# A change to a kernel

A Trainium2 kernel in Tile. Each change is traced through the code before it is run; then its result is given, and at the end why.

## The inputs

From the reference program:

~~~python
D_MODEL = 1024
BATCH = 1
SEQ = 1024
DEPTH = 2
N_MIXERS = 2
NORM_EPS = 1e-5
DILATED_GROUPS = ((128, 1), (512, 4), (2048, 16))
N_GROUPS = len(DILATED_GROUPS)
ATTN_HEADS = 8
HEAD_DIM = D_MODEL // ATTN_HEADS
ATTN_WIDTH = ATTN_HEADS * HEAD_DIM
ATTN_IN = N_GROUPS * 3 * ATTN_WIDTH
ATTN_BLOCK = 128
ROPE_THETA = 10000.0
GLA_HEADS = 4
GLA_KEY_DIM = D_MODEL // 2
GLA_VAL_DIM = D_MODEL
GLA_DK = GLA_KEY_DIM // GLA_HEADS
GLA_DV = GLA_VAL_DIM // GLA_HEADS
GLA_GATE_RANK = 16
GLA_GATE_NORMALIZER = 16.0
GLA_CHUNK = 64
GLA_IN = 2 * GLA_KEY_DIM + 2 * GLA_VAL_DIM + GLA_GATE_RANK
D_FF = 4 * D_MODEL
kernel_name = "hybrid_dilated_attn_gla_sqrelu"
_drawn_inputs = setup_inputs
def setup_inputs(seed: int = 0) -> dict:
    key = jax.random.key(seed)
    ks = jax.random.split(key, 16)
    n_attn = (DEPTH + 1) // N_MIXERS
    n_gla = DEPTH // N_MIXERS
    def w(k, shape, fan_in):
        return jax.random.normal(k, shape, jnp.float32) * (fan_in ** -0.5)
    def gain(k, shape):
        return 1.0 + 0.02 * jax.random.normal(k, shape, jnp.float32)
    return {
        "x": jax.random.normal(ks[0], (BATCH, SEQ, D_MODEL), jnp.float32),
        "norm_mix_w": gain(ks[1], (DEPTH, D_MODEL)),
        "norm_mlp_w": gain(ks[2], (DEPTH, D_MODEL)),
        "final_norm_w": gain(ks[3], (D_MODEL,)),
        "attn_w_in": w(ks[4], (n_attn, D_MODEL, ATTN_IN), D_MODEL),
        "attn_w_out": w(ks[5], (n_attn, ATTN_WIDTH, D_MODEL), ATTN_WIDTH),
        "gla_w_in": w(ks[6], (n_gla, D_MODEL, GLA_IN), D_MODEL),
        "gla_w_gate_up": w(ks[7], (n_gla, GLA_GATE_RANK, GLA_KEY_DIM), GLA_GATE_RANK),
        "gla_b_gate": 0.02 * jax.random.normal(ks[8], (n_gla, GLA_KEY_DIM), jnp.float32),
        "gla_norm_w": gain(ks[9], (n_gla, GLA_DV)),
        "gla_w_out": w(ks[10], (n_gla, GLA_VAL_DIM, D_MODEL), GLA_VAL_DIM),
        "mlp_w_up": w(ks[11], (DEPTH, D_MODEL, D_FF), D_MODEL),
        "mlp_w_down": w(ks[12], (DEPTH, D_FF, D_MODEL), D_FF),
    }
def setup_inputs(seed=0):
    import zlib
    import numpy as np
    out = dict(_drawn_inputs(seed))
    spreads = {}
    factors = {'norm_mix_w': 2.924,
     'final_norm_w': 9.054,
     'gla_b_gate': 8.0,
     'gla_norm_w': 20.291,
     'norm_mlp_w': 2.728}
    for name, (base, spread) in spreads.items():
        noise = np.random.default_rng([zlib.crc32(name.encode()), seed]).standard_normal(out[name].shape)
        drawn = base * np.exp(spread * noise) if base else spread * noise
        out[name] = __import__('jax').numpy.asarray(drawn.astype(out[name].dtype))
    for name, factor in factors.items():
        out[name] = (out[name] * factor).astype(out[name].dtype)
    return out
~~~

## The kernel

This version passes the check below. Parts that the changes do not touch are left out, as marked.

~~~python
import math
from collections import deque
from contextlib import ExitStack
import concourse.bass as bass
import concourse.tile as tile
from concourse import mybir
from concourse._compat import with_exitstack
F32 = mybir.dt.float32
F32R = mybir.dt.float32r
BF16 = mybir.dt.bfloat16
U32 = mybir.dt.uint32
AF = mybir.ActivationFunctionType
# ... lines 13 to 18 left out
S = 1024
NB = S // P
# ... lines 21 to 36 left out
def hybrid_trunk(ctx, tc, x, norm_mix, norm_mlp, norm_fin, a_in, a_out, g_in, g_up, g_b, g_nw,
# ... lines 38 to 61 left out
    def later(n, fn):
        timed.append((now[0] + n, fn))
# ... lines 64 to 70 left out
    def tick():
# ... lines 72 to 76 left out
        W.pump()
# ... lines 78 to 88 left out
    class Weights:
        def __init__(self):
# ... lines 91 to 96 left out
            self.limit = 5
# ... lines 98 to 131 left out
                    act.activation(both[:, :, 2 * RANK * i:2 * RANK * i + 2 * RANK], both[:, :, :2 * RANK], AF.Copy)
            self.parts[n] = (hi, lo)
        def pump(self):
            while self.ndma < min(self.nprep + RAW, len(self.slots)):
                self.dma()
            n = min(2, len(self.slots) - self.nprep, self.limit - self.nprep + self.freed)
            if n == 2:
                self.prep(dve)
            if n > 0:
                self.prep(self.second)
        def take(self, n):
            while self.nprep < self.used + n:
                self.prep(dve)
            got = [self.parts.pop(i) for i in range(self.used, self.used + n)]
            self.used += n
            return got
        def free(self, n):
            self.freed += n
    W = Weights()
    def cols(w, c0, n, k0=0, nk=KT):
        return w.rearrange("(kt p) c -> p kt c", p=P)[:, k0:k0 + nk, c0:c0 + n]
    def add_two(w, c0, c1):
        W.add(cols(w, c0, 128))
        W.add(cols(w, c1, 128))
    def add_rows(w, k0, by=None):
        for k in range(2):
            W.add(w[P * (k0 + k):P * (k0 + k + 1), :], by and by(k0 + k))
    a_in, a_out, g_in, g_out = a_in[0], a_out[0], g_in[0], g_out[0]
    def plan_gla():
        W.add(cols(g_in, 3072, RANK))
        for h in range(GH):
            add_two(g_in, 512 + DK * h, DK * h)
        for k in range(0, KT, 2):
            add_rows(g_out, k, lambda kt: gnw[:, kt % 2:kt % 2 + 1])
    ident = cst.tile([P, P], F32, name="ident")
    masks = cst.tile([P, 384], F32, name="masks")
    def load_norm_w(row):
        t = k4([P, D], F32, "wbc")
        sp.dma_start(t, bass.AP(tensor=row.tensor, offset=row.offset, ap=[[0, P], [1, D]]))
        return t
    def mm3(ps, sh, sl, mh, ml, start, stop):
        pe.matmul(ps, sh, mh, start=start, stop=False)
        pe.matmul(ps, sh, ml, start=False, stop=False)
        pe.matmul(ps, sl, mh, start=False, stop=stop)
    def split(hi, lo, src, on_act=True):
        if on_act:
            act.activation(hi, src, AF.Copy)
        else:
            dve.tensor_copy(hi, src)
        dve.tensor_tensor(lo, src, hi.bitcast(F32), op=OP.subtract)
    def rstd_of(ss, n, scale):
        v = sm([P, n], "v")
        y = sm([P, n], "y")
        t = sm([P, n], "t")
        dve.tensor_scalar(v, ss, scale, EPS, op0=OP.mult, op1=OP.add)
        act.activation(t, v, AF.Ln)
        act.activation(y, t, AF.Exp, scale=-0.5)
        dve.tensor_tensor(t, y, y, op=OP.mult)
        dve.tensor_tensor(t, t, v, op=OP.mult)
        dve.tensor_scalar(t, t, -0.5, 1.5, op0=OP.mult, op1=OP.add)
        dve.tensor_tensor(y, y, t, op=OP.mult)
        return y
    def row_rstd(rows):
        n = len(rows)
        ss = sm([P, n], "ss")
        for i, r in enumerate(rows):
            junk = t2([P, D], BF16, "junk")
            act.activation(junk, r, AF.Square, accum_out=ss[:, i:i + 1])
        return rstd_of(ss, n, 1.0 / D)
    def norm_scale(rows, wbc, order=(0, 512), step=512, y=None):
        y = row_rstd(rows) if y is None else y
        xn = [k4([P, D], F32, "xn") for _ in rows]
        for c in order:
            sl = slice(c, c + step)
            for i, r in enumerate(rows):
                dve.scalar_tensor_tensor(xn[i][:, sl], r[:, sl], y[:, i:i + 1], wbc[:, sl], op0=OP.mult, op1=OP.mult)
        return xn
    def transpose_pair(src, hi, lo):
        ps = bank("pT").rearrange("p (k t) -> p k t", k=2)
        for k in range(2):
# ... lines 212 to 218 stand in the diff
            mm3(ps, w[0][:, kt, :], w[1][:, kt, :], a, b, kt == 0, kt == KT - 1)
            if kt == 3:
                tick()
            if more and kt == 1 and steps:
# ... lines 223 to 228 stand in the diff
        def __init__(self, hi, lo):
            self.hi, self.lo = hi, lo
        @staticmethod
        def at(tiles, k):
            n = 4 // len(tiles)
            return tiles[k // n][:, k % n, :]
        def parts(self, k):
            return self.at(self.hi, k), self.at(self.lo, k)
    def pieces(c, *sets):
        n = max(len(s) for s in sets)
        sl = slice(256 * c, 256 * c + 256)
        for j in range(n):
            yield tuple(s[j][:, :, sl] if len(s) == n else s[0][:, 2 * j:2 * j + 2, sl] for s in sets)
    class Halves:
        def __init__(self, xs, wbc, up, spill):
            self.xs, self.wbc, self.up, self.spill = xs, wbc, up, spill
            self.xn, self.y = {}, {}
            one = lambda name, dt: [h8([P, 4, 512], dt, name)]
            self.one = one
            self.two = lambda name, dt: [k4([P, 2, 512], dt, name) for _ in range(2)]
            self.a = {}
        def rstd(self, p):
            self.y[p] = row_rstd([self.xs[p][:, 0, :], self.xs[p][:, 1, :]])
        def norm(self, p, order=(0, 512), step=512):
            self.xn[p] = norm_scale([self.xs[p][:, 0, :], self.xs[p][:, 1, :]], self.wbc, order, step,
                                    self.y.pop(p, None))
            if self.spill is not None:
                sp.dma_start(self.spill[256 * p:256 * p + 256, :].rearrange("(i p) d -> p i d", p=P), self.xs[p])
        def turn(self, p, pairs=(0, 2, 1, 3)):
            if p % 2 == 0 and (p // 2, 0) not in self.a:
                for k in range(2):
                    self.a[p // 2, k] = self.one("a", F32)
            xn = self.xn[p]
            for kp in pairs:
                ps = bank("pT").rearrange("p (k t) -> p k t", k=2)
                for k in range(2):
                    for i in range(2):
                        c = 256 * kp + 128 * k
                        pe.transpose(ps[:, k, 128 * i:128 * i + 128], xn[i][:, c:c + 128], ident)
                dst = self.a[p // 2, kp // 2][0]
                act.activation(dst[:, 2 * (kp % 2):2 * (kp % 2) + 2, 256 * (p % 2):256 * (p % 2) + 256], ps, AF.Copy)
        def split(self, name, src, c, hi, lo):
            h = self.up.h
            if name not in h:
                h[name] = Split(hi(name + "h", F32R), lo(name + "l", F32R))
            s = h[name]
            for x, t in pieces(c, src, s.hi):
                act.activation(t, x, AF.Copy)
            for x, t, r in pieces(c, src, s.hi, s.lo):
                dve.tensor_tensor(r, x, t.bitcast(F32), op=OP.subtract)
        def combine(self, c, to, x, y, op):
            for t, u, v in pieces(c, to, x, y):
                dve.tensor_tensor(t, u, v, op=op)
        def cut(self, name, c):
            a = self.a
            src = {"a11": a.get((0, 0)), "a12": a.get((0, 1)), "a22": a.get((1, 1)),
                   "s1": getattr(self, "s1", None), "s2": getattr(self, "s2", None),
                   "s3": a.get((0, 0)), "s4": a.get((0, 1)), "a21": a.get((1, 0))}[name]
            small = name in ("s2", "s3", "s4")
            self.split(name, src, c, self.two if small and self.up.small else self.one, self.two if small else self.one)
        def sum3(self):
            a = self.a
            for c in range(2):
                self.combine(c, a[0, 0], a[0, 0], a[1, 0], OP.subtract)
        def sum4(self):
            a = self.a
            for c in range(2):
                self.combine(c, a[0, 1], a[0, 1], self.s2, OP.subtract)
        def sum1(self, c):
            if c == 0:
                self.s1, self.s2 = self.two("s1", F32), self.two("s2", F32)
            self.combine(c, self.s1, self.a[1, 0], self.a[1, 1], OP.add)
        def sum2(self, c):
            self.combine(c, self.s2, self.s1, self.a[0, 0], OP.subtract)
        def middle(self, tb):
            if tb == 3:
                self.turn(0)
            elif tb == 4:
                self.split("a11", self.a[0, 0], 0, self.one, self.one)
                self.split("a12", self.a[0, 1], 0, self.one, self.one)
# ... lines 309 to 335 left out
        def finish(self):
# ... lines 337 to 343 left out
            up.done(0, P1)
# ... lines 345 to 355 left out
            up.done(1, P1)
# ... lines 357 to 361 left out
            up.done(2, P1)
# ... lines 363 to 369 left out
            up.done(3, P1)
# ... lines 371 to 375 left out
            up.done(0, P6)
# ... lines 377 to 382 left out
            up.done(1, P6)
# ... lines 384 to 388 left out
            up.done(0, P7)
# ... lines 390 to 397 left out
            up.done(1, P7)
# ... lines 399 to 405 left out
            up.done(2, P6)
# ... lines 407 to 413 left out
            up.sums(0)
# ... lines 415 to 417 left out
    class Up:
# ... lines 419 to 489 left out
        def product(self, p, s, ks=range(4)):
            w = self.part[p]
            if s == 6:
                wh, wl = w["d"][:, 0], w["d"][:, 1]
            else:
                wh, wl = (t[:, s % 2] for t in w["aabbgg"[s]])
            h = self.h[self.OPERANDS[s]]
            st = self.st.setdefault(p, {})
            b = "XYXVXZV"[s]
            first = s in (0, 1, 3, 5)
            if first and ks[0] == 0:
                st[b] = bank("p" + b)
            for k in ks:
                xh, xl = h.parts(k)
                for n, (u, v) in enumerate(((wh, xh), (wh, xl), (wl, xh))):
                    pe.matmul(st[b], u[:, k, :], v, start=first and k + n == 0, stop=k == 3 and n == 2,
                              skip_group_check=True)
# ... lines 507 to 513 left out
        def done(self, p, s):
# ... lines 515 to 555 left out
        def sums(self, p):
            st = self.st.pop(p)
            c11, c12, rb = st["c11"], st["c12"], st["rb"]
            s = k4([P, 2, 512], F32, "s12")
            dve.tensor_tensor(s[:, 0, :], rb[:, 0, :], rb[:, 1, :], op=OP.add)
            dve.tensor_tensor(s[:, 1, :], s[:, 0, :], c11, op=OP.subtract)
            self.store(p, 3, s)
            u = k4([P, 2, 512], F32, "s34")
            dve.tensor_tensor(u[:, 0, :], c11, rb[:, 0, :], op=OP.subtract)
            dve.tensor_tensor(u[:, 1, :], c12, s[:, 1, :], op=OP.subtract)
            self.store(p, 5, u)
        def run(self, tail):
# ... lines 568 to 570 left out
            self.done(2, 4)
            self.stage(3, 3)
            self.done(1, 6)
# ... lines 574 to 580 left out
            self.done(3, 2)
            self.squared(2, 5)
            self.add(2, 6)
            self.sums(1)
# ... lines 585 to 589 left out
            self.done(3, 4)
# ... lines 591 to 595 left out
            self.sums(2)
# ... lines 597 to 601 left out
            for p in range(4, NP):
                for s in range(7):
                    self.product(p, s)
                    if s == 0:
# ... lines 606 to 608 left out
                        else:
                            self.done(p, 0)
                    if (p, s) == (4, 1):
                        self.squared(p - 1, 6)
                    if s == 1:
                        self.sums(p - 1)
# ... lines 615 to 617 left out
                    elif s > 0 and (p, s) != (4, 1):
                        self.done(p, s - 1)
# ... lines 620 to 625 left out
        def end(self):
            self.done(NP - 1, 6)
            self.sums(NP - 1)
# ... lines 629 to 637 left out
    class Values:
# ... lines 639 to 698 left out
        def product(self, n, blocks=range(4)):
            g, q, m = self.place(n)
            s = "BABABAB"[q]
            fresh = q in (0, 1, 2, 6)
            if fresh and m == 0 and blocks[0] == 0:
                self.acc[s] = [bank("p" + s) for _ in range(4)]
            th, tl = self.cut[n]
            for k in range(2):
                sh, sl = self.h[ORDER[q]].parts(2 * m + k)
                for t in blocks:
                    c = slice(128 * t, 128 * t + 128)
                    for v, (a, b) in enumerate(((sh, th), (sh, tl), (sl, th))):
                        pe.matmul(self.acc[s][t], a[:, c], b[:, k, :], start=fresh and m + k + v == 0,
                                  stop=m == 1 and k == 1 and v == 2, skip_group_check=True)
# ... lines 713 to 728 left out
        def sums(self, n):
            g, q, m = self.place(n)
            if q == 0 and g and m == 0:
                for t in range(4):
                    self.add("c21", "B", t, g - 1)
            for t in (2 * m, 2 * m + 1):
                if q == 1:
                    self.copy("c11", "B", t, g)
                elif q == 2:
                    self.add("c11", "A", t, g)
                elif q == 3:
                    self.copy("c22", "B", t, g)
                elif q == 4:
                    self.copy("c12", "A", t, g)
                elif q == 5:
                    self.add("c12", "B", t, g)
                elif q == 6:
                    self.copy("c21", "A", t, g)
                    self.add("c22", "A", t, g)
        def step(self, n):
            self.sums(n)
# ... lines 750 to 808 left out
    def load_values(g, h):
        v = k4([P, NB, HD], F32, "v")
# ... lines 811 to 891 left out
    class Heads(Up):
        SLOTS = (0, 1, 3, 2, 6, 4, 5)
        flat = HEADS * NG
        def __init__(self, h):
# ... lines 896 to 898 left out
            self.w = a_in.rearrange("(kt p) (b c) -> p kt b c", p=P, c=AW)
# ... lines 900 to 1010 left out
    def merges(h, done):
# ... lines 1012 to 1016 left out
        def finish(half):
            done(h, half, merge(rows.pop(half), *part.pop(half)))
# ... lines 1019 to 1061 left out
        for half in range(2):
# ... lines 1063 to 1073 left out
    for p in range(NB // 2):
# ... lines 1075 to 1118 left out
    vals.sums(2)
    hs.sum1(1)
    hs.cut("s1", 1)
    vals.sums(3)
# ... lines 1123 to 1133 left out
    vals.sums(4)
    vals.sums(5)
# ... lines 1136 to 1145 left out
    for n in range(6, 8):
        vals.sums(n)
# ... lines 1148 to 1157 left out
    for n in range(8, vals.STEPS):
# ... lines 1159 to 1171 left out
        vals.sums(n)
# ... lines 1173 to 1177 left out
    class Turned:
# ... lines 1179 to 1182 left out
        def load_x(self, tb):
            if tb < NB and tb not in self.loaded:
# ... lines 1185 to 1188 left out
        def turn(self, p):
            if self.n == p < 4:
                self.n += 1
                t = self.o[p]
                for kp in range(2):
                    transpose_pair(lambda k, i: t[:, i, 256 * kp + 128 * k:256 * kp + 128 * k + 128],
                                   self.t[0][kp][:, :, 256 * p:256 * p + 256], self.t[1][kp][:, :, 256 * p:256 * p + 256])
    ol = []
    turned = Turned(ol, x[0])
    for p in range(heads.count):
        h, g = divmod(p, NG)
        if g == 1 and h:
            plan_merges(h - 1, 14 * p)
        if p == heads.count - 1:
            for k in range(0, KT, 2):
                add_rows(a_out, k)
            c = 14 * p
            at(c + 3, lambda: (ol.extend(ahead_h8(0)), W.dma(), W.dma()), 0)
            at(c + 4, lambda: (W.dma(), W.dma()), 0)
            for t in (6, 8, 9, 10):
                at(c + t, lambda: W.prep(dve), 7)
            at(c + 8, lambda: turned.turn(0), 7)
            at(c + 9, lambda: (turned.load_x(0), turned.load_x(1)))
            at(c + 11, lambda: turned.turn(1), 7)
            at(c + 17, lambda: ol.extend(ahead_h8(1)), 9)
        heads.run_head(p)
    def drain_to(mark):
        while mark not in reached:
            steps.popleft()()
            now[0] += 1
            run_due()
    def tail():
        c = clock[0]
        heads.follow(heads.count - 1, c, ((6, 7, 8, 9), (9, 10, 11, 12), (11, 12, 13, 14)))
        load, start, finish = merges(HEADS - 1, merged)
        rows = {}
        for _ in range(3):
            advance()
        def early(half):
            t = rows[half] = h8([P, 4, 512], F32, "ol2")
            sp.dma_start(t[:, :, 0:384], oscr[512 * half:512 * half + 512, 512:896].rearrange("(b p) c -> p b c", p=P))
        at(c + 7, lambda: early(0))
        at(c + 16, lambda: early(1))
        for i, (half, h) in enumerate(((0, 4), (0, 5), (0, 6), (1, 4), (1, 5), (1, 6))):
            at(c + (13 + 3 * i if half == 0 else 21 + i), lambda half=half, h=h: t_head(h, half, rows[half][:, :, HD * (h - 4):HD * (h - 4) + HD]))
        at(c + 15, lambda: (load(0), load(1)), 9)
        at(c + 20, lambda: start(0))
        at(c + 21, lambda: finish(0))
        at(c + 22, lambda: start(1))
        at(c + 23, lambda: finish(1))
        steps.extend([advance] * 40)
    tail()
    def out_proj(layer, wbc_row, o, up):
        oT, xs, load_x = o.t, o.xs, o.load_x
        load_x(0)
        load_x(1)
        rate[0] = 2 - layer
        W.limit = 4
        o.turn(0)
        w = W.take(4)
        def add_block(tb, lhs, w, n, quiet=False):
            last = tb == NB - 1 and n == 1
            ps = bank("pd")
            for k in range(4):
                a, b = lhs(k)
                wh, wl = w[k]
                mm3(ps, a, b, wh[:, 512 * n:512 * n + 512], wl[:, 512 * n:512 * n + 512], k == 0, k == 3)
                if last:
                    W.free(1)
            xx = xs[tb // 2][:, tb % 2, 512 * n:512 * n + 512]
            dve.tensor_tensor(xx, ps, xx, op=OP.add)
            if quiet:
                W.pump()
            else:
                tick()
        for tb in range(NB):
            if tb % 2 == 0:
                o.turn(tb // 2 + 1)
                if layer and tb < 4:
                    o.o.append(ahead_k4(tb // 2 + 2))
# ... lines 1269 to 1274 stand in the diff
        W.limit = 5
        w = W.take(4)
        wbc = load_norm_w(wbc_row)
        st = Halves(xs, wbc, up, xmid)
        for tb in range(NB):
            if tb == 2:
                drain_to((layer, 1))
            for n in range(2):
                if n:
                    st.middle(tb)
                add_block(tb, lambda k: tuple(t[:, k % 2, 128 * (tb % 4):128 * (tb % 4) + 128]
                                              for t in oT1[tb // 4, k // 2]), w, n)
            st.after(tb)
        oT1.clear()
        rate[0] = 1
        st.finish()
    class Down:
        def __init__(self, i, next_norm, spill):
            self.w = m_down[i].rearrange("(m j k p) c -> m k p j c", j=2, k=2, p=P)
            self.next_norm, self.spill = next_norm, spill
            self.sin, self.raw, self.cut = {}, {}, {}
            self.br, self.tc, self.xs = [], [], [None] * 4
            self.acc = {}
            self.fin = {}
        def fetch(self, n):
            if n < 56:
                q, m = divmod(n, 8)
                t = self.sin[n] = k4([P, 2, 512], F32, "sin")
                sp.dma_start(t, acts[m][KEEP.index(ORDER[q])].rearrange("j p c -> p j c"))
        def load(self, n):
            if n >= 56:
                return
            q, m = divmod(n, 8)
            if q == 5:
                return
            k, c = ((1, 0), (0, 0), (0, 1), (1, 1), (1, 1), None, (1, 0))[q]
            if q in (1, 2):
                kept = self.br if q == 1 else self.tc
                if m % 2 == 0:
                    kept.append(h8([P, 4, 512], F32, "kept"))
                t = kept[m // 2][:, 2 * (m % 2):2 * (m % 2) + 2, :]
            else:
                t = self.raw[n] = k4([P, 2, 512], F32, "raw")
            sp.dma_start(t, self.w[m, k][:, :, 512 * c:512 * c + 512])
        def prep(self, n):
            if n >= 56:
                return
            q, m = divmod(n, 8)
            kept = lambda x: x[m // 2][:, 2 * (m % 2):2 * (m % 2) + 2, :]
            sub = lambda o, a, b: dve.tensor_tensor(o, a, b, op=OP.subtract)
            if q in (0, 4):
                t = self.raw.pop(n)
            elif q == 1:
                t = kept(self.br)
            elif q == 2:
                t = kept(self.tc)
                sub(t, t, kept(self.br))
            elif q == 3:
                t = kept(self.tc)
                sub(t, self.raw.pop(n), t)
            elif q == 5:
                t = kept(self.br)
                sub(t, kept(self.tc), t)
            else:
                t = self.raw.pop(n)
                sub(t, t, kept(self.tc))
            got = []
            for src in (self.sin.pop(n), t):
                hi, lo = k4([P, 2, 512], F32R, "dh"), k4([P, 2, 512], F32R, "dl")
                split(hi, lo, src)
                got += [hi, lo]
            self.cut[n] = got
        def product(self, n, blocks=range(4)):
            q, m = divmod(n, 8)
            s = "BABABAB"[q]
            fresh = q in (0, 1, 2, 6)
            if fresh and m == 0:
                self.acc[s] = [bank("p" + s) for _ in range(4)]
            sh, sl, th, tl = self.cut[n]
            for k in range(2):
                for t in blocks:
                    c = slice(128 * t, 128 * t + 128)
                    for v, (a, b) in enumerate(((sh, th), (sh, tl), (sl, th))):
                        pe.matmul(self.acc[s][t], a[:, k, c], b[:, k, :], start=fresh and m + k + v == 0,
                                  stop=m == 7 and k == 1 and v == 2, skip_group_check=True)
# ... lines 1360 to 1412 left out
                y = row_rstd([self.rows(tb)])
                dve.scalar_tensor_tensor(o, self.rows(tb), y[:, 0:1], self.wbc, op0=OP.mult, op1=OP.mult)
                sp.dma_start(out[0, 128 * tb:128 * tb + 128, :], o)
            elif n >= 52:
                ss = sm([P, 2, 2], "ss")
                for t in (2 * (n - 52), 2 * (n - 52) + 1):
                    self.fin[t] = (ss, k4([P, D], F32, "fin"))
                    self.half_out(t, 1)
        def between(self, t):
            hs, mixed = self.hs, self.mixed
            if t == 0:
                mixed.rounded(0)
                hs.cut("a12", 0)
                mixed.remain(0)
            elif t == 1:
                hs.rstd(2)
                hs.cut("a12", 1)
                mixed.prep(1)
            elif t == 2:
                hs.norm(2)
                hs.cut("a11", 0)
            else:
                hs.rstd(3)
                hs.cut("a11", 1)
                hs.norm(3)
                mixed.prep(2)
        def half_out(self, t, n):
            ss, o = self.fin[t]
            sl = slice(512 * n, 512 * n + 512)
            r = self.rows(4 + t)[:, sl]
            junk = t2([P, 512], F32, "junk")
            act.activation(junk, r, AF.Square, accum_out=ss[:, t % 2, n:n + 1])
            dve.tensor_tensor(o[:, sl], r, self.wbc[:, sl], op=OP.mult)
        def run_end(self):
            for t in range(4):
                self.product(54, [t])
                self.product(55, [t])
                self.add("B", 1, t, 0)
                if self.spill is not None:
                    self.between(t)
                    continue
                self.half_out(t, 0)
                if t % 2 == 0:
                    continue
                ss, _ = self.fin[t]
                v = sm([P, 2], "v")
                dve.tensor_tensor(v, ss[:, :, 0], ss[:, :, 1], op=OP.add)
                y = rstd_of(v, 2, 1.0 / D)
                for u in (t - 1, t):
                    _, o = self.fin.pop(u)
                    dst = out[0, 512 + 128 * u:640 + 128 * u, :]
                    k = u % 2
                    act.activation(o[:, :512], o[:, :512], AF.Copy, scale=y[:, k:k + 1])
                    sp.dma_start(dst[:, :512], o[:, :512])
                    dve.tensor_scalar(o[:, 512:], o[:, 512:], y[:, k:k + 1], None, op0=OP.mult)
                    sp.dma_start(dst[:, 512:], o[:, 512:])
    def mlp(i, up, next_norm, spill):
        d = Down(i, next_norm, spill)
        up.run(d.early)
        up.end()
        d.run()
        d.run_end()
        return d
    up = Up(0)
    out_proj(0, norm_mlp[0], turned, up)
    down = mlp(0, up, norm_mix[1], xscr)
    gc = r6([P, 1158], "gc")
    gup, reset, gnw = gc[:6 * RANK, 0:512], gc[:, 512:1024], gc[:, 1156:1158]
    gm, bgate = gc[:, 1024:1152].bitcast(U32), gc[:, 1152:1156]
    sp.dma_start(gm, gmask)
    sp.dma_start(bgate, g_b[0].rearrange("(h p) -> p h", p=P))
    for i in range(6):
        sp.dma_start(gup[RANK * i:RANK * i + RANK, :], g_up[0])
    sp.dma_start(gnw, g_nw[0].rearrange("(j p) -> p j", p=P))
    pool.memset(reset, 1.0)
    pool.memset(reset.rearrange("p (c s) -> p c s", s=CH)[:, :, 0:1], 0.0)
    def gla_values():
        hs, m = down.hs, down.mixed
        m.product(0)
        hs.turn(2)
# ... lines 1493 to 1500 stand in the diff
        m.sums(2)
        m.product(2)
        m.prep(4)
        hs.sum1(1)
        hs.cut("s1", 1)
        m.load(6)
        m.sums(3)
        m.product(3)
        m.prep(5)
        for c in range(2):
            hs.sum2(c)
        hs.cut("s2", 0)
        m.load(7)
        m.total(6)
        for n in range(4, m.STEPS):
# ... lines 1516 to 1523 stand in the diff
            if n == 4:
                m.load(9)
            m.product(n)
            if n == 4:
                hs.sum4()
                hs.cut("s4", 0)
            elif n == 5:
                hs.cut("s4", 1)
                hs.sum3()
                hs.cut("s3", 0)
            elif n == 6:
                hs.cut("s3", 1)
                hs.cut("a22", 0)
            elif n == 7:
                hs.cut("a22", 1)
            if n != 13:
                m.logs()
                if n >= 7:
                    m.begin()
            if n + 3 < m.STEPS:
                m.total(n + 3)
            if n == 22:
                plan_gla()
                W.limit = 3
            if n in (20, 21):
                hs.cut("a21", n - 20)
            if n >= 24:
                W.pump()
        for t in range(4):
            m.add("c21", "B", t, 1)
        return [[m.h["a11"], m.h["a12"]], [m.h["a21"], m.h["a22"]]]
    def load_head(scr, h, name):
        t = h8([P, NB, DV], F32, name)
        sp.dma_start(t, scr.rearrange("(b p) c -> p b c", p=P)[:, :, DV * h:DV * h + DV])
        return t
    def gla_unit(h, V, G, q_m, k_m, q_s, kd, dec):
        st = {}
        def a_step(j):
            ps = bank("pA").rearrange("p (b c) -> p b c", c=P)
            for i in range(4):
                b = 4 * j + i
                pe.matmul(ps[:, i, :], k_m[:, b, :], q_m[:, b, :], start=True, stop=True)
            dve.copy_predicated(AM[:, 4 * j:4 * j + 4, :], gm[:, None, :].to_broadcast([P, 4, P]), ps)
        def u_step(b):
            if b == NB - 1:
                return
            ps = bank("pU")[:, :DV]
            pe.matmul(ps, kd[:, b, :], V[:, b, :], start=True, stop=True)
            if b % 4 == 0:
                st["Sb"] = k4([P, 4, DV], F32, "Sb")
            new = st["Sb"][:, b % 4, :]
            if b == 0:
                act.activation(new, ps, AF.Copy)
            else:
                dve.scalar_tensor_tensor(new, st[b], dec[:, b:b + 1], ps, op0=OP.mult, op1=OP.add)
            st[b + 1] = new
        def o_step(b):
            i = b % 2
            if i == 0:
                st["o"] = [], sm([P, 2], "gss"), t2([P, 2, DV], F32, "gy")
            po, ss, y = st["o"]
            po.append(bank("pO")[:, :DV])
            if b:
                pe.matmul(po[i], q_s[:, b, :], st[b], start=True, stop=False)
            pe.matmul(po[i], AM[:, b, :], V[:, b, :], start=b == 0, stop=True)
            act.activation(y[:, i, :], po[i], AF.Square, accum_out=ss[:, i:i + 1])
            if i == 0:
                return
            def scaled():
                r = rstd_of(ss, 2, 1.0 / DV)
                for k in range(2):
                    dve.scalar_tensor_tensor(y[:, k, :], po[k], r[:, k:k + 1], G[:, b - 1 + k, :],
                                             op0=OP.mult, op1=OP.mult)
                if h == GH - 1:
                    head3[b // 2] = y
                else:
                    sp.dma_start(oscr[128 * b - 128:128 * b + 128, DV * h:DV * h + DV].rearrange("(i p) c -> p i c", p=P), y)
            later(1, scaled)
        def start():
            a_step(0)
            a_step(1)
            u_step(0)
        def pair(b):
            for i in range(2):
                o_step(b + i)
            for i in range(2):
                if b + 1 + i < NB:
# ... lines 1611 to 1614 left out
        for p in range(NB // 2):
# ... lines 1616 to 1623 left out
                steps.append(lambda p=p - 1: t_y(p))
        if h == GH - 1:
            steps.append(lambda: reached.add((1, 0)))
            for p in (2, 3):
                steps.append(pause)
                steps.append(lambda p=p: t_y(p))
            steps.append(lambda: reached.add((1, 1)))
    head2, head3 = {}, {}
    def load_y(p):
        t = t2([P, 2, DV], F32, "yl")
        sp.dma_start(t, oscr[256 * p:256 * p + 256, 512:512 + DV].rearrange("(b p) c -> p b c", p=P))
        return t
    def t_y(p):
        t = head2.pop(p)
        t_half1(p, 0, [t[:, i, :] for i in range(2)])
        y = head3.pop(p)
        t_half1(p, 1, [y[:, i, :] for i in range(2)])
    def gates(h, half, dec):
        eb = k4([P, 2, 512], F32, "eb")
        es = t2([P, 512], F32, "es")
        a = t2([P, 512], F32, "ga")
        m = t2([P, 512], F32, "gmn")
        ch = lambda t: t.rearrange("p (b c s) -> p c b s", c=2, s=CH)
        e_q, e_k, e_s, a_c, m_c = ch(eb[:, 0, :]), ch(eb[:, 1, :]), ch(es), ch(a), ch(m)
        def exp(o, t, sign):
            act.activation(o, t, AF.Exp, scale=sign / GNORM)
        def first():
            ps = bank("pg")
            pe.matmul(ps, gu[:, DK * h:DK * h + DK], lrT[:, 512 * half:512 * half + 512], start=True, stop=True)
            act.activation(a, ps, AF.Abs, bias=bgate[:, h:h + 1])
            dve.tensor_scalar(m, ps, bgate[:, h:h + 1], 0.0, op0=OP.add, op1=OP.min)
            act.activation(a, a, AF.Exp, scale=-1.0)
            act.activation(a, a, AF.Ln, bias=1.0)
            dve.tensor_tensor(m, m, a, op=OP.subtract)
        def second():
            dve.tensor_tensor_scan(a, reset, m, 0.0, op0=OP.mult, op1=OP.add)
            end = [a_c[:, c, :, CH - 1:CH].to_broadcast([P, 4, CH]) for c in range(2)]
            dve.tensor_tensor(m_c[:, 0], a_c[:, 0], end[0], op=OP.subtract)
            dve.tensor_tensor(m_c[:, 1], end[1], a_c[:, 1], op=OP.subtract)
        def third():
            exp(e_q[:, 1], a_c[:, 1], 1.0)
            exp(e_k[:, 1], a_c[:, 1], -1.0)
            exp(e_s[:, 0], a_c[:, 0], 1.0)
            exp(e_q[:, 0], m_c[:, 0], 1.0)
            exp(e_k[:, 0], m_c[:, 0], -1.0)
            exp(e_s[:, 1], m_c[:, 1], 1.0)
            d = dec[:, :, 4 * half:4 * half + 4]
            dve.tensor_copy(d[:, 0, :], e_s[:, 0, :, CH - 1])
            dve.tensor_copy(d[:, 1, :], e_q[:, 1, :, CH - 1])
            dve.tensor_tensor(d[:, 2, :], d[:, 0, :], d[:, 1, :], op=OP.mult)
        first()
        later(2, second)
        later(3, third)
        return eb, es
    ready = {}
    def start_gates(n):
        if n < 2 * GH:
            h, half = divmod(n, 2)
            if half == 0:
                ready[h] = (sm([P, 3, NB], "dec"), {})
            ready[h][1][half] = gates(h, half, ready[h][0])
    def gla_keys(h):
        dec, got = ready[h]
        w = W.take(2)
        q_m = k4([P, NB, P], F32, "q_m")
        k_m = k4([P, NB, P], F32, "k_m")
        q_s = k4([P, NB, P], F32, "q_s")
        kd = k4([P, NB, DK], F32, "kd")
        for half in range(2):
            eb, es = got.pop(half)
            bl = slice(4 * half, 4 * half + 4)
            d = [dec[:, c, bl].unsqueeze(2).to_broadcast([P, 4, CH]) for c in range(2)]
            bs = lambda t: t.rearrange("p (b s) -> p b s", s=P)
            def k_done(ps, bl=bl, eb=eb, es=es, d=d):
                kdT = t2([P, 4, P], F32, "kdT")
                dve.tensor_tensor(k_m[:, bl, :], bs(ps), bs(eb[:, 1, :]), op=OP.mult)
                dve.tensor_tensor(kdT[:, :, :CH], k_m[:, bl, :CH], d[1], op=OP.mult)
                dve.tensor_tensor(kdT[:, :, CH:], bs(ps)[:, :, CH:], bs(es)[:, :, CH:], op=OP.mult)
                def kd_T():
                    pk = bank("pk").rearrange("p (b d) -> p b d", d=DK)
# ... lines 1704 to 1719 stand in the diff
        W.free(2)
        return q_m, k_m, q_s, kd, dec[:, 2, :]
    ol, turn1 = [], []
    hT = gla_values()
    W.take(1)
    AM = k4([P, NB, P], F32, "AM")
    pool.memset(AM, 0.0)
    lg = h8([P, S + 512], F32R, "lg")
    lrT, gu = lg[:6 * RANK, :S], lg[:6 * RANK, S:]
    mid, last = slice(2 * RANK, 4 * RANK), slice(4 * RANK, 6 * RANK)
    act.activation(gu, gup, AF.Copy)
    dve.tensor_tensor(gu[mid], gup[mid], gu[mid].bitcast(F32), op=OP.subtract)
# ... lines 1732 to 1738 stand in the diff
            if kt == 3:
                tick()
        l = lrT[:, 512 * half:512 * half + 512]
        act.activation(l, ps[:6 * RANK, :], AF.Copy)
        dve.tensor_tensor(l[last], ps[last, :], l[last].bitcast(F32), op=OP.subtract)
        tick()
    W.free(1)
    W.limit = 4
    for h in range(GH):
        rows = []
        later(3, lambda: rows.extend((load_head(gvscr, h, "V"), load_head(ggscr, h, "gG"))))
        got = gla_keys(h)
        gla_unit(h, *rows, *got)
    W.limit = 5
    up = Up(1)
    out_proj(1, norm_mlp[1], turn1[0], up)
    mlp(1, up, norm_fin, None)
_INS = ["x", "norm_mix_w", "norm_mlp_w", "final_norm_w", "attn_w_in", "attn_w_out", "gla_w_in",
        "gla_w_gate_up", "gla_b_gate", "gla_norm_w", "gla_w_out", "mlp_w_up", "mlp_w_down"]
def _tables():
    import numpy as np
    inv = (10000.0 ** (-np.arange(0, HD, 2, dtype=np.float64) / HD)).astype(np.float32)
    ang = (np.arange(S, dtype=np.float32)[:, None] * inv[None, :]).astype(np.float32)
    cos, sin = np.cos(ang).T, np.sin(ang).T
    tab = np.empty((P, 2, S), np.float32)
    tab[:64, 0], tab[64:, 0] = cos, cos
    tab[:64, 1], tab[64:, 1] = sin, -sin
    q = np.arange(P)[:, None]
    k = np.arange(256)[None, :]
    msk = np.zeros((P, 384), np.float32)
    rel = P + q - k
    msk[:, :256] = np.where((rel >= 0) & (rel <= P), 0.0, NEG)
    m = np.arange(P)[None, :]
    msk[:, 256:] = np.where((m <= q) & ((q - m) % 2 == 0), 0.0, NEG)
    s, c = np.arange(P)[:, None], np.arange(P)[None, :]
    gmask = (s <= c).astype(np.uint32)
    return {"tab": tab, "msk": msk, "gmask": gmask, "ident": np.eye(P, dtype=np.float32)}
def kernel(**inputs):
    import numpy as _np
    import concourse.bacc as _bacc
    import concourse.tile as _tile
    from concourse import mybir as _mybir
    from concourse.bass_utils import run_bass_kernel_spmd as _run
    nc = _bacc.Bacc("TRN2", target_bir_lowering=False, num_devices=1, dynamic_dma_scratch_size=1024)
    arrays, args = {}, []
    given = [(n, _np.ascontiguousarray(inputs[n])) for n in _INS] + list(_tables().items())
    for name, a in given:
        arrays[f"in_{name}_dram"] = a
        args.append(nc.dram_tensor(f"in_{name}_dram", a.shape, _mybir.dt.from_np(a.dtype), kind="ExternalInput").ap())
    args.append(nc.dram_tensor("out_0_dram", (1, S, D), F32, kind="ExternalOutput").ap())
    with _tile.TileContext(nc) as tc:
        hybrid_trunk(tc, *args)
    r = _run(nc, [arrays], core_ids=[0])
    return r.results[0]["out_0_dram"]
~~~

## The check

Each version is built for the chip and then run in the instruction-level simulator with its race detector on. The run must end, and the outputs must be finite and agree with the reference within bounds. A version can fail by a data race, a semaphore race, a deadlock, NaN or inf, wrong values, a read of memory that it has not written, or a refusal by the build. The simulator fills memory that was never written with NaN and refuses most reads of bytes that still belong to an earlier tile. Tile gives a tile its slot at its first write; tiles of one tag take their slots in the order in which the code first writes them, while other ready work may be reordered; a deadlock over slots is found when the kernel is built.

## Change 1, to the kernel above

~~~diff
--- before.py
+++ after.py
@@ -212,7 +212,7 @@
             for i in range(2):
                 pe.transpose(ps[:, k, 128 * i:128 * i + 128], src(k, i), ident)
         split(hi, lo, ps)
-    def dense_T(w, hT, half, done, more=None):
+    def dense_T(w, hT, half, done, more=None, first=None):
         ps = bank("pd")
         for kt in range(KT):
             a, b = hT[half][kt // 4].parts(kt % 4)
@@ -223,6 +223,8 @@
                 steps.popleft()()
             if more and kt == 5:
                 more()
+            if first and kt == 2:
+                first()
         done(ps)
         tick()
     class Split:
@@ -1269,6 +1271,8 @@
             load_x(tb + 2)
             if tb == (NB - 4 if layer else 3):
                 W.limit = 6
+            if tb == NB - 1 and layer:
+                W.limit = 8
             for n in range(2):
                 add_block(tb, lambda k: tuple(t[k // 2][:, k % 2, 128 * tb:128 * tb + 128] for t in oT), w, n, layer == 0 and tb == NB - 1 and n == 1)
         drain_to((layer, 0))
@@ -1493,8 +1497,8 @@
         m.prep(3)
         m.load(4)
         m.product(1, [0, 1])
+        m.product(1, [2, 3])
         hs.turn(3)
-        m.product(1, [2, 3])
         m.load(5)
         hs.sum1(0)
         hs.cut("s1", 0)
@@ -1516,8 +1520,10 @@
             if n != 13:
                 m.guard()
                 m.close()
-            m.sums(n)
+            if n != 5:
+                m.sums(n)
             if n == 4:
+                m.sums(5)
                 hs.cut("s2", 1)
             m.prep(n + 2)
             m.load(n + (4 if n < 5 else 5))
@@ -1704,16 +1710,18 @@
                     for i in range(4):
                         pe.transpose(pk[:, i, :], kdT[:, i, :], ident)
                     act.activation(kd[:, bl, :], pk, AF.Copy)
-                later(2, kd_T)
+                later(3 if h + half == 0 else 2, kd_T)
             def q_done(ps, bl=bl, eb=eb, es=es, d=d):
                 dve.scalar_tensor_tensor(q_m[:, bl, :], bs(ps), DK ** -0.5, bs(eb[:, 0, :]), op0=OP.mult, op1=OP.mult)
                 dve.tensor_tensor(q_s[:, bl, CH:], q_m[:, bl, CH:], d[0], op=OP.mult)
                 dve.scalar_tensor_tensor(q_s[:, bl, :CH], bs(ps)[:, :, :CH], DK ** -0.5, bs(es)[:, :, :CH],
                                          op0=OP.mult, op1=OP.mult)
-            start_gates(2 * h + half + 1)
+            late = h + half == 0
+            if not late:
+                start_gates(2 * h + half + 1)
             if h == GH - 1 and half:
                 ol.extend(ahead_k4(p) for p in range(2))
-            dense_T(w[0], hT, half, k_done)
+            dense_T(w[0], hT, half, k_done, None, late and (lambda: start_gates(1)))
             if h == GH - 1 and half:
                 turn1.append(Turned(ol, xscr))
             dense_T(w[1], hT, half, q_done, half and (lambda: [t.turn(0) for t in turn1]))
@@ -1732,7 +1740,7 @@
     for half in range(2):
         ps = bank("pd")
         for kt in range(KT):
-            if half and kt == 2:
+            if half and kt == 4:
                 start_gates(0)
             for n, t in enumerate(hT[half][kt // 4].parts(kt % 4)):
                 pe.matmul(ps[:6 * RANK, :], W.both[:, kt, :], t, start=kt + n == 0, stop=kt + n == KT)
~~~

### Trace

1. Hunks in order.
- `dense_T`: new hook `first`, called when kt == 2.
- `out_proj`: `W.limit = 8` for tb == 7 of layer 1 (`Weights` hi/lo tiles).
- `gla_values`: `hs.turn(3)` (bank "pT", tile `a[1,1]`) goes behind `m.product(1, [2, 3])`.
- `gla_values` loop: `m.sums(5)` is pulled into trip n == 4 (banks A, buffer c11).
- `kd_T` of head 0, half 0: delay 3 instead of 2 (tile `kdT`, bank "pk").
- `start_gates(1)` moves from before the first `dense_T` to its kt == 2.
- Low-rank gate loop: `start_gates(0)` moves from kt == 2 to kt == 4 of half 1 (tiles `eb`, `es`, `ga`, `gmn`, `dec`).

2. `W.limit = 8`. At tb = 7 of layer 1, does an early prep lock a slot? The plan is 1 + 8 + 8 = 17 entries; 9 were freed before `out_proj`. Limit 6 gives nprep up to 15, and limit 8 gives 17, so the tick after (7, n=0) can prep the last two. The old code did this after the four `W.free(1)` of (7, n=1). If the new tiles must wait for a slot, the holders include the `w[k]` tiles read by the (7, n=1) matmuls. Those matmuls read `w[k]`, `oT` and a "pd" bank, none first written after the prep. The tile counts are in omitted lines. No cycle is visible.

3. `hs.turn(3)`. Who reads `a[1,1]` first? `hs.sum1(0)` through `self.combine(c, self.s1, self.a[1, 0], self.a[1, 1], OP.add)`, still after the turn. `xn[3]` comes from `hs.norm(3)` in `between(3)`. `product(1)` has q = 0, m = 1, so it takes no new bank and its accumulation into B for blocks 2 and 3 is merely earlier. Both are TensorE work, and the Trainium skill's PSUM page says matmuls complete in program order. Closed by the unchanged place of `hs.sum1(0)`.

4. `m.sums(5)` at n = 4. With two steps per q, n = 4 is q = 2, m = 0 and n = 5 is q = 2, m = 1. The latter does `self.add("c11", "A", t, g)` for t = 2, 3. Are those A banks complete? A for q = 1 is written by products 2 and 3; `m.product(3)` stands before the loop. c11 blocks 2, 3 were copied from B by `m.sums(3)`. The next writer of A is q = 3, n = 6 (not fresh, so it accumulates), later than either place. The attention part calls `vals.sums(4)` and `vals.sums(5)` side by side too. The bodies of `add`, `guard` and `close` are omitted; the printed ordering holds.

5. `first` hook. The call is `dense_T(w[0], hT, half, k_done, None, late and (lambda: ...))`; for other halves `late` is False and the hook is skipped. `start_gates(1)` needs `ready[0]`, made by `start_gates(0)`, and `lrT[:, 512:1024]`, complete before `gla_keys`. Ticks after it: kt 3 (1), end of dense_T w[0] (2: `second`), kt 3 of w[1] (3: `third`). The consumer is `k_done` of half 1, a whole dense_T later. In order.

6. `kd_T` delay. `k_done` half 0 runs, then its end tick is 1, kt 3 of w[1] is 2, and the end of w[1] is 3. So `kd_T` is issued before half 1, and `kd` is first read by `u_step(0)` of `gla_unit`, after `gla_keys` returns. No read is overtaken.

7. `start_gates(0)`. `first()` reads `lrT[:, 0:512]`, which half 0 finished: fine. But `second` and `third` are deferred by `later(2, second)` and `later(3, third)`, with `timed.append((now[0] + n, fn))`. How many ticks stand before the first reader? That reader is `k_done` of half 0 in `gla_keys(0)`, called by `done(ps)` after the kt loop and before dense_T's own end tick.

8. Before the change, with the call at kt 2 and now = T:
- low-rank kt 3 tick: T+1.
- end of half tick: T+2, `second` issues.
- dense_T w[0] kt 3 tick: T+3, `third` issues.
- kt 4 to 7, then `k_done`.
The three ticks needed are exactly the three available.

9. After the change the call comes at kt 4, so the kt 3 tick is already spent. With now = U:
- end of half tick: U+1, nothing due.
- `W.free(1)`, `W.limit = 4`, `later(3, ...)`, `W.take(2)`: no tick.
- dense_T w[0] kt 3 tick: U+2, `second` issues.
- `k_done` is called with `third` still due at U+3.
- end tick of dense_T: U+3, `third` issues, too late.

10. Can something else advance the clock? The body of `tick` is partly omitted. `rate[0]` was set to 1 after the first projection, and `drain_to` shows one `now[0] += 1` per step. The step pop at kt == 1 needs `more`, which is None here. A tick worth two units would be required, and no printed line suggests one.

11. What does `k_done` read? `dve.tensor_tensor(k_m[:, bl, :], bs(ps), bs(eb[:, 1, :]), op=OP.mult)` reads `eb`, whose only writers are the `exp(e_k...)` and `exp(e_q...)` calls of `third`. `d[1]` reads `dec[:, 1, 0:4]`, also written only in `third`; `bs(es)` likewise. Tile derives dependencies from program order, so these reads get no edge from the later writes. `eb` has no slot and no written byte when the read is issued. The later hook of step 5 does not help, since it fills half 1's tiles and `dec` columns 4 to 7.

12. Weighing: steps 2 to 6 show no fault. Step 9 is independent of schedule: the multiply in `k_done` precedes the only writes of its operand in program order. The forecast is a read of memory never written, in `eb`, then in `dec` and `es`. The remaining doubt is the unseen body of `tick`, and whether the builder objects to such a tile earlier.

Verdict before the run: it reads memory that it has not written, or goes out of bounds (chance of passing: 13 in 100).

### Result

The version read memory that it had not written, or went out of bounds.

~~~text
RuntimeError: Attempt to read data for sbuf tensor eb_14694 (id: 2010) accessed memory that's potentially conflicting with
  - dh_14446 (line 49, id: 1982)
~~~

## Trying a fix

Steps 9 and 11 found this fault. The refused read of `eb_14694` (id 2010) is the multiply in `k_done`; `dh_14446` (line 49, id 1982) earlier held those bytes. The repair restores a third tick before `k_done`, and kt == 3 supplies it.

~~~diff
--- before.py
+++ after.py
@@ -1741,5 +1741,5 @@
         ps = bank("pd")
         for kt in range(KT):
-            if half and kt == 4:
+            if half and kt == 3:
                 start_gates(0)
             for n, t in enumerate(hT[half][kt // 4].parts(kt % 4)):
~~~

At kt == 3 the call stands before that trip's matmuls and its tick, so three ticks again precede `k_done`: `second` is issued at the end of the half and `third` at the kt 3 tick of the first `dense_T`. The start is still one trip later than before the change. No tile or bank is added. The remaining risk is a second fault among the other hunks, in the omitted bodies of `guard` and `close` or the slots behind `W.limit = 8`, hidden until now. Chance of passing: 88 in 100.

The patched version passed the check.

The run confirms that one trip earlier is enough; it was not run on a chip. It does not prove the other hunks singly. The patch cures the fault and gives up one of the two trips by which `start_gates(0)` was delayed. That the refused read "is the multiply in `k_done`" is an inference: the message names the tensor read, not the instruction. The printed lines show no second place to mend.

## Why change 1 failed

A value must be written before its reader in traced order. The rule comes from Tile, which takes dependencies from the order of the accesses in the code; it is not a rule of the chip. Before the change, the tick at kt 3 of the low-rank loop came after `start_gates(0)` and protected the read. A chip would be harmed too, since the multiply takes other bytes as gate factors (not run).

The trace in hindsight. The cause was reached in steps 7 to 11, and step 9 decided it. Step 2 is false in one phrase: it says the (7, n=1) matmuls "read" a "pd" bank and counts it with what is "none first written after the prep". They write that bank, and `ps = bank("pd")` for n = 1 comes after the tick that does the prep. The patched version keeps `W.limit = 8` and passes. Steps 2, 4 and 10 leaned on left-out bodies (`Weights`, `add`, `guard`, `close`, `tick`). The results bear out step 10's reading: the clock did not advance far enough at kt 4, and it did at kt 3. The trace named no second fault, and none showed.

To carry over. When a call that queues work by tick count is moved, recount the ticks between its new place and the first reader of what each queued function writes, minding whether that reader stands before or after its own routine's closing tick.
